# A change to a kernel

A Trainium2 kernel in Tile. Each change is traced through the code before it is run; then its result is given, and at the end why.

## The inputs

From the reference program:

~~~python
D_MODEL = 1024
BATCH = 1
SEQ = 256
DEPTH = 1
D_MIX = D_MODEL
HEAD_DIM = 64
NSA_HEADS = 8
NSA_KV_HEADS = 2
NSA_WIDTH = NSA_HEADS * HEAD_DIM
KV_W = NSA_KV_HEADS * HEAD_DIM
CONV_GROUPS = 8
CONV_WIDTH = D_MIX - NSA_WIDTH
CONV_K = 3
CMP_BLK = 32
CMP_STRIDE = 16
SEL_BLK = 64
SEL_TOPN = 8
WINDOW = 512
Q_BLK = 64
FORCE_SCORE = 1e4
REL_BUCKETS = 32
REL_MAX_DIST = 128
PEER_HEADS = 8
PEER_NKEYS = 128
PEER_EXPERTS = PEER_NKEYS * PEER_NKEYS
PEER_QDIM = 128
PEER_TOPK = 16
PEER_CHUNK = 128
EPS = 1e-6
IN_SIZES = (NSA_WIDTH, KV_W, KV_W, KV_W, KV_W, KV_W, KV_W, NSA_HEADS * 3,
            CONV_WIDTH, CONV_WIDTH, CONV_WIDTH)
IN_COLS = sum(IN_SIZES)
SPLIT_POINTS = tuple(int(v) for v in np.cumsum(IN_SIZES)[:-1])
ATT_HEADS = 8
ATT_HEAD_DIM = 128
ATT_WIDTH = ATT_HEADS * ATT_HEAD_DIM
MOBA_BLOCK = 256
MOBA_TOPK = 3
Q_CHUNK = 128
ROPE_THETA = 500000.0
ROPE_DIM = ATT_HEAD_DIM // 4
GDN_HEADS = 8
GDN_KDIM = 128
GDN_VDIM = 128
GDN_KWIDTH = GDN_HEADS * GDN_KDIM
def setup_inputs(seed=0):
    out = dict(first_inputs(seed))
    for name, value in second_inputs(seed + 1).items():
        if name != "x":
            out[name + "_2"] = value
    return out
def setup_inputs(seed=0):
    import zlib
    import numpy as np
    out = dict(_drawn_inputs(seed))
    spreads = {}
    factors = {'ln_ffn_g': 2.837, 'cmp_pe_k': 8.0, 'norm_attn_g': 3.153, 'norm_conv_g': 3.226}
    for name, (base, spread) in spreads.items():
        noise = np.random.default_rng([zlib.crc32(name.encode()), seed]).standard_normal(out[name].shape)
        drawn = base * np.exp(spread * noise) if base else spread * noise
        out[name] = __import__('jax').numpy.asarray(drawn.astype(out[name].dtype))
    for name, factor in factors.items():
        out[name] = (out[name] * factor).astype(out[name].dtype)
    return out
~~~

## The kernel

This version passes the check below. Parts that the changes do not touch are left out, as marked.

~~~python
import numpy as np
from contextlib import ExitStack
import concourse.bass as bass
import concourse.tile as tile
from concourse import mybir
from concourse._compat import with_exitstack
F32 = mybir.dt.float32
F32R = mybir.dt.float32r
F16 = mybir.dt.float16
I32 = mybir.dt.int32
U32 = mybir.dt.uint32
AF = mybir.ActivationFunctionType
ALU = mybir.AluOpType
AX = mybir.AxisListType
PSUM = bass.MemoryType.PSUM
EPS = 1e-6
NEG = -1e30
class Loads:
    def __init__(self, eng, pool, order, ahead, tag):
        self.eng, self.pool, self.order, self.n, self.tag = eng, pool, order, ahead, tag
        self.loaded = self.used = 0
        self.cap = len(order)
        self.t = {}
    def fill(self):
        while self.loaded < min(self.used + self.n, self.cap):
            t = self.pool.tile([128, 1024], F32, tag=self.tag, name=self.tag)
            self.eng.dma_start(t, self.order[self.loaded])
            self.t[self.loaded] = t
            self.loaded += 1
    def next(self):
        self.fill()
        t = self.t.pop(self.used)
        self.used += 1
        return t
class Splits:
    def __init__(self, nc, loads, pool, ahead):
        self.nc, self.loads, self.pool, self.n = nc, loads, pool, ahead
        self.eng = nc.vector
        self.cut = self.used = 0
        self.hl = {}
        self.part = None
        self.alt = {}
    def upper(self, n=3):
        if self.part is None and self.cut < min(self.used + n, len(self.loads.order)):
            t = self.loads.next()
            h, l = self.alt[self.cut]() if self.cut in self.alt else [self.pool.tile([128, 1024], F32R, tag=n, name=n) for n in ("wh", "wl")]
            self.nc.scalar.copy(h, t)
            self.part = t, h, l
    def fill(self, n=None):
        n = self.n if n is None else n
        while self.cut < min(self.used + n, len(self.loads.order)):
            self.upper(n)
            t, h, l = self.part
            self.eng.tensor_tensor(l, t, h.bitcast(F32), op=ALU.subtract)
            self.hl[self.cut] = (h, l)
            self.cut += 1
            self.part = None
            self.loads.fill()
    def take(self, n):
        self.fill(n)
        r = [self.hl.pop(self.used + i) for i in range(n)]
        self.used += n
        return r
    def next(self):
        self.fill(1)
        r = self.hl.pop(self.used)
        self.used += 1
        self.fill()
        return r
class Robin:
    def __init__(self, width):
        self.active, self.queue, self.width = [], [], width
    def add(self, gen):
        self.queue.append(gen)
    def step(self):
        if self.queue and len(self.active) < self.width:
            self.active.append(self.queue.pop(0))
        for g in list(self.active):
            try:
                next(g)
            except StopIteration:
                self.active.remove(g)
        return bool(self.active or self.queue)
    def drain(self):
        while self.step():
            pass
def split3(nc, out, pairs, mid=None):
    n = len(pairs)
    for i, ((wh, wl), (xh, xl)) in enumerate(pairs):
        if mid is not None:
            mid(i)
        nc.tensor.matmul(out, lhsT=wh, rhs=xh, start=(i == 0), stop=False)
        nc.tensor.matmul(out, lhsT=wh, rhs=xl, start=False, stop=False)
        nc.tensor.matmul(out, lhsT=wl, rhs=xh, start=False, stop=(i == n - 1))
@with_exitstack
def tile_block(ctx, tc, a, VEC, out):
    nc = tc.nc
    V, S, P, T = nc.vector, nc.scalar, nc.gpsimd, nc.tensor
    ctx.enter_context(tc.manual_schedule())
    const = ctx.enter_context(tc.tile_pool(reuse_waits="tile", name="const", bufs=1))
    raw = ctx.enter_context(tc.tile_pool(reuse_waits="tile", name="raw", bufs=4))
    spl = ctx.enter_context(tc.tile_pool(reuse_waits="tile", name="spl", bufs=3))
    act = ctx.enter_context(tc.tile_pool(reuse_waits="tile", name="act", bufs=1))
    mmp = ctx.enter_context(tc.tile_pool(reuse_waits="tile", name="mmp", bufs=2, space=PSUM))
    xT = act.tile([128, 8, 256], F32, name="xT")
    vec = const.tile([128, a["vec"].shape[1]], F32, name="vec")
    blobs = {"vec": vec}
    def vc(name, i=0, n=None):
        b, o, w = VEC[name]
        return blobs[b][:, o + i:o + i + (w - i if n is None else n)]
    cn = vc
    ones = const.tile([128, 128], F32, name="ones")
    epst = const.tile([128, 1], F32, name="epst")
    V.memset(ones, 1.0)
    V.memset(epst, EPS)
    hH = act.tile([128, 8, 256], F32R, name="hH")
    hL = act.tile([128, 8, 256], F32R, name="hL")
    modT = const.tile([128, 48], F32, name="modT")
# ... lines 119 to 121 left out
    nsa = ph1.enter_context(tc.tile_pool(reuse_waits="tile", name="nsa", bufs=1))
    n2 = ph1.enter_context(tc.tile_pool(reuse_waits="tile", name="n2", bufs=2))
    mp = ExitStack()
    modp = mp.enter_context(tc.tile_pool(reuse_waits="tile", name="modp", bufs=1))
    modr = mp.enter_context(tc.tile_pool(reuse_waits="tile", name="modr", bufs=8))
    crow = modp.tile([1, 1024], F32, name="crow")
# ... lines 128 to 136 left out
    cb_ = modp.tile([128, 1024], F32, name="cb_")
    def warm(ps, n):
        for _ in range(n):
            T.matmul(ps[:, 0:128], lhsT=ones, rhs=ones, start=True, stop=True)
    for i in range(2):
        ps = mmp.tile([128, 512], F32, tag="mm", name="cps_")
# ... lines 143 to 145 left out
    def col_sums(ps, sq, first, last):
        for tt in range(2):
            T.matmul(ps[:, tt:tt + 1], lhsT=sq[:, 128 * tt:128 * tt + 128], rhs=ones[:, 0:1], start=first and tt == 0, stop=last,
                     skip_group_check=True)
    def spread(out, r, dg):
        for tt in range(2):
            V.tensor_scalar(dg[:, tt], cn("ident"), r[:, tt:tt + 1], None, op0=ALU.mult)
        T.matmul(out, lhsT=ones, rhs=dg.rearrange("p t k -> p (t k)"), start=True, stop=True)
    def rstd(ps, n, out):
        r = n2.tile([128, 2], F32, tag="rcol", name="rcol")
        S.activation(r, ps, AF.Sqrt, bias=epst, scale=1.0 / n)
        V.reciprocal(r, r)
        spread(out, r, n2.tile([128, 2, 128], F32, tag="rs", name="dg", bufs=1))
    def mod_col():
        if m1.used == 48:
            return
        u = ordr[m1.used]
        t = m1.next()
        V.tensor_tensor_reduce(t, t, cb_, 1.0, 0.0, ALU.mult, ALU.add, modT[:, u:u + 1])
        m1.fill()
    kall = nsa.tile([128, 528], F32, name="kall")
    zc = nsa.tile([128, 4, 258], F32, name="zc")
    vrep = nsa.tile([16, 128], F32, name="vrep")
    for t in (kall, zc, vrep):
        V.memset(t, 0.0)
    pooled = []
    def pool_mod():
        u = ordr[m1.used]
        m1.n = 0
        t = m1.next()
        P.tensor_tensor(t, t, cb_, op=ALU.mult)
        pooled.append((t, u))
    def sum_mod():
        t, u = pooled.pop(0)
        S.activation(t, t, AF.Copy, accum_out=modT[:, u:u + 1])
        m1.n = 8 - len(pooled)
        m1.fill()
    A1 = const.tile([128, 8], F32, name="A1")
    A2 = const.tile([128, 8], F32, name="A2")
    b1p = const.tile([128, 8], F32, name="b1p")
    sq = nsa.tile([128, 8, 256], F32, tag="sq", name="sq")
    xr = nsa.tile([128, 8, 256], F32, tag="xr", name="xr")
    nsav = nsa.tile([128, a["nsav"].shape[1]], F32, name="nsav")
    blobs["nsav"] = nsav
    cw1 = nsa.tile([128, 2, 16, 64], F32, tag="cw1", name="cw1")
    bias = nsa.tile([128, 8, 256], F32, name="bias")
    S.activation(sq, xT, AF.Square)
    V.tensor_scalar(b1p, vc("bmod", 8, 8), 1.0, None, op0=ALU.add)
    ps = mmp.tile([128, 256], F32, tag="mm", name="ss")
    warm(ps, 6)
    for k in range(8):
        col_sums(ps, sq[:, k], k == 0, k == 7)
    def spare():
        t = nsa.tile([128, 2, 1024], F32R, tag="cw1", name="wx")
        return t[:, 0], t[:, 1]
    ws.alt[2] = spare
    w1.n = 0
    ws.eng = P
    ws.fill(2)
    ws.eng = V
    ws.fill(3)
    mod_col()
    mod_col()
    pb = mmp.tile([128, 256], F32, tag="mm", name="rbc")
    rs = n2.tile([128, 256], F32, tag="aff2", name="rs", bufs=1)
    rstd(ps[:, 0:2], 1024, pb)
    S.copy(rs, pb)
    for k in range(2):
        P.tensor_tensor(xr[:, k], xT[:, k], rs, op=ALU.mult)
    for k in range(8):
        while m1.used < 2 * k + 2:
            mod_col()
        V.tensor_scalar(A1[:, k:k + 1], modT[:, 8 + k:9 + k], b1p[:, k:k + 1], vc("lnmix", k, 1), op0=ALU.add, op1=ALU.mult)
        V.tensor_tensor(modT[:, k:k + 1], modT[:, k:k + 1], vc("bmod", k, 1), op=ALU.add)
        t = n2.tile([128, 256], F32, tag="aff", name="aff")
        S.activation(t, xr[:, k], AF.Identity, bias=modT[:, k:k + 1], scale=A1[:, k:k + 1])
        S.copy(hH[:, k], t)
        (V if k == 7 else P).tensor_tensor(hL[:, k], t, hH[:, k].bitcast(F32), op=ALU.subtract)
        if k < 6:
            P.tensor_tensor(xr[:, k + 2], xT[:, k + 2], rs, op=ALU.mult)
    w1.n = 4
    w1.fill()
    hooks, marks = [], {3, 7}
    def half_way(i):
        if i in marks:
            for f in hooks:
                f()
    def unit_T(parts=None, ps=None):
        H, L = ws.next()
        ps = mmp.tile([128, 256], F32, tag="mm", name="pj") if ps is None else ps
        split3(nc, ps, [((H[:, 128 * k:128 * k + 128], L[:, 128 * k:128 * k + 128]), x) for k, x in enumerate(parts or h_parts)], half_way)
        return ps
    def units_T(outs, parts, between=None, order=None):
        hl = ws.take(len(outs))
        for k in order or range(8):
            xh, xl = parts[k]
            if between is not None:
                between(k)
            for ps, (H, L) in zip(outs, hl):
                wh, wl = H[:, 128 * k:128 * k + 128], L[:, 128 * k:128 * k + 128]
                T.matmul(ps, lhsT=wh, rhs=xh, start=(k == (order or [0])[0]), stop=False)
                T.matmul(ps, lhsT=wh, rhs=xl, start=False, stop=False)
                T.matmul(ps, lhsT=wl, rhs=xh, start=False, stop=(k == (order or [7])[-1]))
        ws.fill(1)
    h_parts = [(hH[:, k], hL[:, k]) for k in range(8)]
    kcT = nsa.tile([128, 2, 256], F32, name="kcT")
    qT = nsa.tile([128, 4, 256], F32, name="qT")
    vN = nsa.tile([128, 2, 256], F32, name="vN")
    gT = nsa.tile([24, 256], F32, name="gT")
    gN = nsa.tile([128, 2, 24], F32, name="gN")
    oc = nsa.tile([128, 4, 256], F32, name="oc")
    oa = nsa.tile([128, 4, 256], F32, name="oa")
    sqcm = nsa.tile([128, 8, 256], F32, tag="sq", name="sqcm")
    sqc, sqm = sqcm[:, 0:4], sqcm[:, 4:8]
    px = ph1.enter_context(tc.tile_pool(reuse_waits="tile", name="px", bufs=2, space=PSUM))
    def proj():
        o2 = [mmp.tile([128, 256], F32, tag="mm", name="pj") for _ in range(2)] + [px.tile([128, 256], F32, tag="o", name="pj")]
        scr = px.tile([128, 128], F32, tag="t", name="scr")
        units_T(o2, h_parts, lambda k: warm(scr, 12 if k == 0 else 5 if k > 1 else 0))
        for i in range(2):
            S.copy(kcT[:, i], o2[i])
        yield
        S.activation(gT, o2[2][0:24], AF.Tanh, scale=0.5)
        yield
        for m in range(4):
            S.activation(qT[:, m], unit_T(), AF.Copy, scale=0.125)
            if m == 2:
                for tt in range(2):
                    pt = px.tile([128, 24], F32, tag="s1", name="pg", bufs=1)
                    T.transpose(pt, gT[:, 128 * tt:128 * tt + 128], cn("ident")[0:24, 0:24])
                    V.tensor_scalar(gN[:, tt], pt, 0.5, 0.5, op0=ALU.mult, op1=ALU.add)
            yield
        for i in range(2):
            S.copy(kall[:, 256 * i:256 * i + 256], unit_T())
            yield
        ps = [px.tile([128, 256], F32, tag=t, name="pv", bufs=1) for t in ("s1", "s0")]
        for u in range(2):
            H, L = ws.next()
            for tt in range(2):
                s = slice(128 * tt, 128 * tt + 128)
                for kk in range(4):
                    k = 4 * u + kk
                    cs = slice(256 * kk, 256 * kk + 256)
                    T.matmul(ps[tt], lhsT=hH[:, k, s], rhs=H[:, cs], start=(k == 0), stop=False)
                    T.matmul(ps[tt], lhsT=hH[:, k, s], rhs=L[:, cs], start=False, stop=False)
                    T.matmul(ps[tt], lhsT=hL[:, k, s], rhs=H[:, cs], start=False, stop=(k == 7))
                half_way(3 + 4 * tt)
            if u == 1:
                for tt in range(2):
                    S.copy(vN[:, tt], ps[tt])
            yield
        for i in range(4):
            ccs = n2.tile([128, 256], F32, tag="cc", name="cc")
            S.copy(ccs, unit_T())
            yield
            V.tensor_tensor(zc[:, i, 2:258], unit_T(), ccs, op=ALU.mult)
            yield
            y = n2.tile([128, 256], F32, tag="y", name="y")
            w = lambda j: vc("convw", 3 * i + j, 1)
            V.tensor_scalar(y, zc[:, i, 2:258], w(2), None, op0=ALU.mult)
            V.scalar_tensor_tensor(y, zc[:, i, 1:257], w(1), y, ALU.mult, ALU.add)
            V.scalar_tensor_tensor(y, zc[:, i, 0:256], w(0), y, ALU.mult, ALU.add)
            V.tensor_tensor(oc[:, i], unit_T(), y, op=ALU.mult)
            yield
            S.activation(sqc[:, i], oc[:, i], AF.Square)
    kcmp = kall[:, 512:528]
    PcT = nsa.tile([128, 2, 128], F32, name="PcT")
    Vbd = nsa.tile([128, 4, 128], F32, name="Vbd")
    def compress():
        for i, (w2, pen) in enumerate((("wk2", "pek"), ("wv2", "pev"))):
            blk = n2.tile([128, 2, 16, 15], F32, tag="blk", name="blk")
            for g in range(2):
                src = kcT[64 * g:64 * g + 64, i]
                for u in range(2):
                    win = bass.AP(tensor=src.tensor, offset=src.offset + u, ap=[src.ap[0], [2, 16], [16, 15]])
                    pe = vc(pen)[64 * g:64 * g + 64, u:32:2]
                    V.tensor_tensor(blk[64 * u:64 * u + 64, g], win, pe.unsqueeze(2).to_broadcast([64, 16, 15]), op=ALU.add)
                yield
            ps = px.tile([64, 2, 16], F32, tag="t", name="cps")
            for j in range(16):
                T.matmul(ps[:, :, 0:15], lhsT=cw1[:, i, j], rhs=blk[:, :, j], start=(j == 0), stop=(j == 15))
            yield
            gl = n2.tile([128, 16], F32, tag="gl", name="gl")
            for g in range(2):
                S.activation(gl[64 * g:64 * g + 64, 0:15], ps[:, g, 0:15], AF.Gelu_apprx_tanh)
            yield
            if i == 0:
                p2 = px.tile([128, 16], F32, tag="t", name="cp2")
                T.matmul(p2[:, 0:15], lhsT=vc(w2), rhs=gl[:, 0:15], start=True, stop=True)
                yield
                V.tensor_copy(kcmp[:, 0:15], p2[:, 0:15])
            else:
                p2 = px.tile([16, 128], F32, tag="t", name="cp3")
                T.matmul(p2[0:15], lhsT=gl[:, 0:15], rhs=vc(w2), start=True, stop=True)
                yield
                V.tensor_copy(vrep[0:15], p2[0:15])
                p3 = px.tile([128, 128], F32, tag="t", name="cp4")
                T.matmul(p3, lhsT=cn("rep")[0:16], rhs=vrep, start=True, stop=True)
                yield
                V.tensor_tensor(Vbd, cn("hm").rearrange("p (m c) -> p m c", m=4), p3.unsqueeze(1).to_broadcast([128, 4, 128]), op=ALU.mult)
    def cmp_attn():
        while units[0] < 6:
            yield
        for tt in range(2):
            ps = [px.tile([128, 4, 16], F32, tag="t", name="sc") for _ in range(2)]
            for h in range(8):
                p0 = 64 * (h // 4)
                T.matmul(ps[h // 4][:, h % 4], lhsT=qT[p0:p0 + 64, h % 4, 128 * tt:128 * tt + 128], rhs=kcmp[p0:p0 + 64],
                         start=True, stop=True)
            if tt == 0:
                start_heads()
            yield
            e = n2.tile([128, 8, 16], F32, tag="ce", name="ce")
            m = n2.tile([128, 8, 1], F32, tag="cm", name="cm")
            for g in range(2):
                V.tensor_tensor(e[:, 4 * g:4 * g + 4], ps[g], vc("cbias", 128 * tt + 64 * g, 64).rearrange("p (h n) -> p h n", h=4), op=ALU.add)
            V.tensor_reduce(m, e, axis=AX.X, op=ALU.max)
            V.tensor_tensor(e, e, m.to_broadcast([128, 8, 16]), op=ALU.subtract)
            S.activation(e, e, AF.Exp)
            yield
            V.tensor_reduce(m, e, axis=AX.X, op=ALU.add)
            V.reciprocal(m, m)
            V.scalar_tensor_tensor(m, gN[:, tt].rearrange("p (h b) -> p h b", b=3)[:, :, 0:1], cn("rowm")[:, tt:tt + 1], m, ALU.mult, ALU.mult)
            V.tensor_tensor(e, e, m.to_broadcast([128, 8, 16]), op=ALU.mult)
            pt = px.tile([128, 128], F32, tag="o", name="ct")
            T.transpose(pt, e.rearrange("p h n -> p (h n)"), cn("ident"))
            yield
            S.copy(PcT[:, tt], pt)
    ops = {}
    def head(h):
        m, g = h % 4, h // 4
        p0 = 64 * g
        while units[0] < 8:
            yield
        s1 = px.tile([128, 512], F32, tag="s1", name="s1", bufs=1)
        s0 = px.tile([128, 256], F32, tag="s0", name="s0", bufs=1)
        ks = kall[p0:p0 + 64, 0:512]
        T.matmul(s1, lhsT=qT[p0:p0 + 64, m, 128:256], rhs=ks, start=True, stop=True)
        T.matmul(s0, lhsT=qT[p0:p0 + 64, m, 0:128], rhs=ks.rearrange("p (b k) -> p b k", b=2)[:, :, 0:128], start=True, stop=True)
        yield
        e1 = n2.tile([128, 2, 256], F32, tag="e1", name="e1")
        e0 = n2.tile([128, 2, 128], F32, tag="e0", name="e0")
        mx = n2.tile([128, 4], F32, tag="mx", name="mx")
        sm = n2.tile([128, 4], F32, tag="sm", name="sm")
        for b in range(2):
            V.tensor_tensor_reduce(e0[:, b], s0[:, 128 * b:128 * b + 128], bias[:, h, 128:256], 1.0, NEG, ALU.add, ALU.max, mx[:, b:b + 1])
            V.tensor_tensor_reduce(e1[:, b], s1[:, 256 * b:256 * b + 256], bias[:, h], 1.0, NEG, ALU.add, ALU.max, mx[:, 2 + b:3 + b])
        V.tensor_scalar(mx, mx, -1.0, None, op0=ALU.mult)
        marked["scores"] += 1
        yield
        for b in range(2):
            S.activation(e0[:, b], e0[:, b], AF.Exp, bias=mx[:, b:b + 1], accum_out=sm[:, b:b + 1])
            S.activation(e1[:, b], e1[:, b], AF.Exp, bias=mx[:, 2 + b:3 + b], accum_out=sm[:, 2 + b:3 + b])
        yield
        V.reciprocal(sm, sm)
        V.tensor_tensor(sm.rearrange("p (t b) -> p t b", t=2), sm.rearrange("p (t b) -> p t b", t=2), gN[:, :, 3 * h + 1:3 * h + 3], op=ALU.mult)
        for b in range(2):
            V.tensor_scalar(e0[:, b], e0[:, b], sm[:, b:b + 1], None, op0=ALU.mult)
            V.tensor_scalar(e1[:, b], e1[:, b], sm[:, 2 + b:3 + b], None, op0=ALU.mult)
        yield
        t0 = px.tile([128, 2, 256], F32, tag="t", name="t0")
        t1 = px.tile([128, 2, 128], F32, tag="t", name="t1")
        for b in range(2):
            T.transpose(t0[:, b, 0:128], e0[:, b], cn("ident"))
            T.transpose(t0[:, b, 128:256], e1[:, b, 0:128], cn("ident"))
            T.transpose(t1[:, b], e1[:, b, 128:256], cn("ident"))
        yield
        p0t = n2.tile([128, 2, 256], F32, tag="p0", name="p0t")
        p1t = n2.tile([128, 2, 128], F32, tag="p1", name="p1t")
        S.copy(p0t, t0)
        V.tensor_copy(p1t, t1)
        marked["copies"] += 1
        yield
        if g == 0:
            ops[m] = px.tile([128, 256], F32, tag="o", name="ops")
            T.matmul(ops[m], lhsT=Vbd[:, m], rhs=PcT.rearrange("p t k -> p (t k)"), start=True, stop=False, skip_group_check=True)
        o = ops[m]
        for b in range(2):
            vs = lambda kt: vN[:, kt, 128 * b + 64 * g:128 * b + 64 * g + 64]
            last = (b == 1 and g == 1)
            T.matmul(o[p0:p0 + 64], lhsT=vs(0), rhs=p0t[:, b], start=False, stop=False, skip_group_check=True)
            T.matmul(o[p0:p0 + 64, 128:256], lhsT=vs(1), rhs=p1t[:, b], start=False, stop=last, skip_group_check=True)
        yield
        if g == 1:
            S.copy(oa[:, m], ops.pop(m))
            S.activation(sqm[:, m], oa[:, m], AF.Square)
    marked = {"scores": 0, "copies": 0, "heads": 0}
    mix = {}
    def counted(g):
        yield from g
        marked["heads"] += 1
    def norm_conv():
        while marked["scores"] < 8:
            yield
        ps = px.tile([128, 256], F32, tag="s0", name="ss", bufs=1)
        for i in range(4):
            col_sums(ps, sqc[:, i], i == 0, i == 3)
        yield
        while marked["copies"] < 8:
            yield
        S.activation(dum, epst, AF.Sqrt)
        ssa[0] = px.tile([128, 256], F32, tag="o", name="ssa")
        for i in range(3):
            col_sums(ssa[0], sqm[:, i], i == 0, False)
        r = px.tile([128, 256], F32, tag="s1", name="rc", bufs=1)
        rstd(ps[:, 0:2], 512, r)
        sum_mod()
        sum_mod()
        yield
        yield from halves(oc, 4, r, [(hH[:, k], hL[:, k]) for k in range(4, 8)])
    def halves(src, k0, r, hl):
        last = None
        for k in range(5):
            if k < 4:
                t = n2.tile([128, 256], F32, tag="aff", name="aff")
                V.scalar_tensor_tensor(t, src[:, k], vc("nmix", k0 + k, 1), r, ALU.mult, ALU.mult)
                S.copy(hl[k][0], t)
            if last is not None:
                V.tensor_tensor(hl[k - 1][1], last, hl[k - 1][0].bitcast(F32), op=ALU.subtract)
            last = t
            yield
    ssa = [None]
    dum = const.tile([128, 1], F32, name="dum")
    rr = Robin(1)
    def start_heads():
        marks.clear()
        marks.update((3, 7))
        rr.width = 3
        for m in range(4):
            rr.add(counted(head(m)))
            rr.add(counted(head(m + 4)))
    def beside():
        rr.step()
        units[1] += 1
        if units[0] > 9 and m1.used < 34 and (units[1] % 2 == 0 or units[0] < 14):
            mod_col()
    units = [0, 0]
    hooks.append(beside)
    for _ in proj():
        units[0] += 1
        n = units[0]
        if n == 1:
            nc.sync.dma_start(nsav, a["nsav"])
            for i in range(2):
                nc.sync.dma_start(cw1[:, i], a["cw1"][i])
            nc.sync.dma_start(bias, a["rbias"])
        if n == 3:
            marks.clear()
            marks.update((3, 7))
            rr.add(compress())
            rr.add(cmp_attn())
        if n == 5:
            m1.cap = 48
            m1.fill()
        if n == 8:
            ws.eng = P
    rr.active.append(norm_conv())
    ws.fill(3)
    for _ in range(6):
        pool_mod()
    while marked["heads"] < 8:
        rr.step()
    rr.drain()
    hooks.clear()
    ahl = nsa.tile([128, 2, 4, 256], F32R, tag="xr", name="ahl")
    col_sums(ssa[0], sqm[:, 3], False, True)
    ra = px.tile([128, 256], F32, tag="s0", name="ra", bufs=1)
    rstd(ssa[0][:, 0:2], 512, ra)
    sum_mod()
    sum_mod()
    parts = [(ahl[:, 0, k], ahl[:, 1, k]) for k in range(4)]
    for _ in halves(oa, 0, ra, parts):
        pass
    parts += [(hH[:, k], hL[:, k]) for k in range(4, 8)]
    ws.alt[ws.used + 3] = spare
    sq2 = nsa.tile([128, 8, 256], F32, tag="sq", name="sq2")
    banks = [(mmp, "mm", None), (mmp, "mm", None), (px, "s1", 1), (px, "t", None), (px, "t", None)]
    def bank(k):
        p, tag, b = banks[k % 5]
        return p.tile([128, 256], F32, tag=tag, name="pj", **({"bufs": b} if b else {}))
    o8 = [bank(k) for k in range(3)]
    units_T(o8, parts, None, [4, 5, 6, 7, 0, 1, 2, 3])
    ss2 = px.tile([128, 256], F32, tag="o", name="ss2")
    sum_mod()
    sum_mod()
    for k in range(8):
        if 3 <= k + 2 < 8:
            o8.append(unit_T(parts, bank(k + 2)))
        V.tensor_tensor(modT[:, 16 + k:17 + k], modT[:, 16 + k:17 + k], vc("bmod", 16 + k, 1), op=ALU.add)
        V.scalar_tensor_tensor(xT[:, k], o8[k], modT[:, 16 + k:17 + k], xT[:, k], ALU.mult, ALU.add)
        S.activation(sq2[:, k], xT[:, k], AF.Square)
        if k > 1:
            col_sums(ss2, sq2[:, k - 2], k == 2, False)
        while m1.used < min(36 + 2 * k, 48):
            mod_col()
    col_sums(ss2, sq2[:, 6], False, False)
    V.tensor_tensor(modT[:, 24:48], modT[:, 24:48], vc("bmod", 24, 24), op=ALU.add)
    V.scalar_tensor_tensor(A2, modT[:, 32:40], 1.0, vc("lnffn"), ALU.add, ALU.mult)
    col_sums(ss2, sq2[:, 7], False, True)
    rs2 = px.tile([128, 256], F32, tag="s0", name="rs2", bufs=1)
    rstd(ss2[:, 0:2], 1024, rs2)
    warm(px.tile([128, 128], F32, tag="o", name="scr"), 0)
    prev = None
    for k in range(9):
        if k < 8:
            t = n2.tile([128, 256], F32, tag="aff", name="aff")
            V.scalar_tensor_tensor(t, xT[:, k], A2[:, k:k + 1], rs2, ALU.mult, ALU.mult)
            S.activation(hH[:, k], t, AF.Identity, bias=modT[:, 24 + k:25 + k])
        if prev is not None:
            V.scalar_tensor_tensor(hL[:, k - 1], prev, modT[:, 23 + k:24 + k], hH[:, k - 1].bitcast(F32), ALU.add, ALU.subtract)
        prev = t
    q2 = [mmp.tile([128, 256], F32, tag="mm", name="pj") for _ in range(2)]
    units_T(q2, h_parts)
    mp.close()
    ph1.close()
    NK = 128
    NA = 29
    HALF = 64
    GS = 1024.0
    NA_SEG = [16 // (i + 1) for i in range(8)]
    SEG = [sum(NA_SEG[:i]) for i in range(9)]
    NC = SEG[8] + 8
    pe_ = ExitStack()
    ou = ExitStack()
    pk_p = pe_.enter_context(tc.tile_pool(reuse_waits="tile", name="pk_p", bufs=1))
    actp = pe_.enter_context(tc.tile_pool(reuse_waits="tile", name="actp", bufs=NA + 1))
    dsp = ctx.enter_context(tc.tile_pool(name="dsp", bufs=1, space=bass.MemoryType.DRAM))
    dact = dsp.tile([HALF - NA, 128, 256], F32, name="dact")
    wp = pe_.enter_context(tc.tile_pool(reuse_waits="tile", name="wp", bufs=2))
    gps = pe_.enter_context(tc.tile_pool(reuse_waits="tile", name="gps", bufs=2, space=PSUM))
    G = pk_p.tile([128, HALF, 256], F32, name="G")
    iT = pk_p.tile([128, 2, 256], F16, name="iT")
    gB = pk_p.tile([128, 2, 256], F16, name="gB")
    iota2 = pk_p.tile([128, 128, 2], F16, name="iota2")
    V.tensor_copy(iota2, cn("iota").unsqueeze(2).to_broadcast([128, 128, 2]))
    ro = ExitStack()
    rp1 = ro.enter_context(tc.tile_pool(reuse_waits="tile", name="rp1", bufs=1))
    rp2 = ro.enter_context(tc.tile_pool(reuse_waits="tile", name="rp2", bufs=2))
    rps = ro.enter_context(tc.tile_pool(reuse_waits="tile", name="rps", bufs=1, space=PSUM))
    pk = [actp.tile([128, 2, 128], F32, tag="act", name="pk") for _ in range(4)]
    qp = [actp.tile([128, 256], F32, tag="act", name="qp") for _ in range(8)]
    for i in range(4):
        nc.sync.dma_start(pk[i], a["pk"][:, 256 * i:256 * i + 256].rearrange("p (h k) -> p h k", h=2))
    pu = [a["pu"][j] for j in range(NK)]
    pv = [a["pv"][j] for j in range(NK)]
    seq = []
    for half in range(2):
        j0 = half * HALF
        ahead = NA if half else HALF
        seq += [("u", j0 + j) for j in range(ahead)]
        seq.append(("g", half))
        for j in range(HALF):
            seq.append(("v", j0 + j))
            if ahead + j < HALF:
                seq.append(("u", j0 + ahead + j))
    ul = Loads(nc.sync, raw, [pu[j] if k == "u" else pv[j] for k, j in seq if k != "g"], 4, "raw")
    us = Splits(nc, ul, spl, 2)
    for h in range(2):
        S.copy(qp[h], q2[h])
    us.eng = V
    for h in range(2, 8):
        if h == 7:
            us.fill(1)
        ps = unit_T()
        if h == 7:
            us.fill(2)
        S.copy(qp[h], ps)
    scs = {}
    def scores(tt):
        ts_ = slice(128 * tt, 128 * tt + 128)
        for p in range(2):
            for hh in range(2):
                ps = rps.tile([128, 4, 128], F32, tag=f"sc{p}{hh}", name="rsc")
                for h4 in range(4):
                    h = 4 * hh + h4
                    T.matmul(ps[:, h4], lhsT=qp[h][64 * p:64 * p + 64, ts_], rhs=pk[h // 2][64 * p:64 * p + 64, h % 2], start=True, stop=True)
                    scs[tt, h, p] = ps[:, h4]
    def top16(chains, n):
        wks = [rp2.tile([128, n], F32, tag="wk", name="wk") for _ in chains]
        for (s, v, x) in chains:
            V.max(v[:, 0:8], s)
        for (s, v, x) in chains:
            V.max_index(x[:, 0:8], v[:, 0:8], s)
        for (s, v, x), wk in zip(chains, wks):
            V.match_replace(wk, v[:, 0:8], s, NEG)
        for (s, v, x), wk in zip(chains, wks):
            V.max(v[:, 8:16], wk)
        for (s, v, x), wk in zip(chains, wks):
            V.max_index(x[:, 8:16], v[:, 8:16], wk)
    def routing(tt):
        ts_ = slice(128 * tt, 128 * tt + 128)
        v16 = rp1.tile([128, 8, 2, 16], F32, tag="v16", name="v16")
        ix = rp1.tile([128, 8, 2, 16], U32, tag="ix", name="ix")
        for h in range(8):
            top16([(scs[tt, h, p], v16[:, h, p], ix[:, h, p]) for p in range(2)], 128)
            yield 2.0, 0.0
        if tt == 0:
            scores(1)
        xf = rp1.tile([128, 8, 2, 16], F32, tag="xf", name="xf")
        V.tensor_copy(xf, ix)
        V.tensor_scalar(xf[:, :, 0], xf[:, :, 0], 128.0, None, op0=ALU.mult)
        yield 0.4, 0.0
        cs = rp1.tile([128, 8, NC], F32, tag="cs", name="cs")
        ce = rp1.tile([128, 8, NC], F32, tag="ce", name="ce")
        for dst, src in ((cs, v16), (ce, xf)):
            for i in range(8):
                n = NA_SEG[i]
                V.tensor_tensor(dst[:, :, SEG[i]:SEG[i] + n], src[:, :, 1, 0:n], src[:, :, 0, i:i + 1].to_broadcast([128, 8, n]), op=ALU.add)
            V.tensor_tensor(dst[:, :, SEG[8]:NC], src[:, :, 0, 8:16], src[:, :, 1, 0:1].to_broadcast([128, 8, 8]), op=ALU.add)
            yield 1.0, 0.0
        tv = rp1.tile([128, 8, 16], F32, tag="tv", name="tv")
        tx = rp1.tile([128, 8, 16], U32, tag="tx", name="tx")
        txf = rp1.tile([128, 8, 16], F32, tag="txf", name="txf")
        for h in range(0, 8, 2):
            top16([(cs[:, i], tv[:, i], tx[:, i]) for i in (h, h + 1)], NC)
            yield 1.3, 0.0
        V.tensor_copy(txf, tx)
        gt = rp1.tile([128, 8, 16], F32, tag="gt", name="gt")
        sm = rp1.tile([128, 8, 1], F32, tag="sm", name="sm")
        V.tensor_tensor(gt, tv, tv[:, :, 0:1].to_broadcast([128, 8, 16]), op=ALU.subtract)
        yield 0.4, 0.0
        ev = rp1.tile([128, 8, 16], F32, tag="ev", name="ev")
        eqs = []
        for h in range(8):
            eq = rp2.tile([128, 16, NC], F32, tag="eq", name="eq")
            V.tensor_tensor(eq, cn("iota")[:, 0:NC].unsqueeze(1).to_broadcast([128, 16, NC]),
                            txf[:, h].unsqueeze(2).to_broadcast([128, 16, NC]), op=ALU.is_equal)
            P.tensor_tensor(eq, eq, ce[:, h].unsqueeze(1).to_broadcast([128, 16, NC]), op=ALU.mult)
            if h == 0:
                S.activation(gt, gt, AF.Exp)
            eqs.append(eq)
            yield 0.9, 1.85
            if h:
                V.tensor_reduce(ev[:, h - 1], eqs.pop(0), axis=AX.X, op=ALU.add)
                yield 0.9, 0.0
        V.tensor_reduce(sm, gt, axis=AX.X, op=ALU.add)
        V.reciprocal(sm, sm)
        V.tensor_tensor(gt, gt, sm.to_broadcast([128, 8, 16]), op=ALU.mult)
        yield 0.6, 0.0
        V.tensor_reduce(ev[:, 7], eqs.pop(0), axis=AX.X, op=ALU.add)
        yield 0.9, 0.0
        yield 0.3, 0.0
        pe = gps.tile([128, 128], F32, tag="g", name="pe")
        pg = gps.tile([128, 128], F32, tag="g", name="pg")
# ... lines 690 to 692 left out
        ei = rp1.tile([128, 128], I32, tag="ei", name="ei")
        e2 = rp1.tile([128, 2, 128], I32, tag="e2", name="e2")
# ... lines 695 to 698 left out
        r1 = rp1.tile([128, 128], F32, tag="r1", name="r1")
# ... lines 700 to 703 left out
    def gates(half, tt):
        built = made = None
        for b in range(18):
# ... lines 707 to 709 left out
            if built is not None:
                A8, Bk, t0 = built
                ps = gps.tile([128, 8, HALF], F32, tag="g", name="gp")
# ... lines 713 to 716 left out
            if b < 16:
                t0 = 128 * tt + 8 * b
                A8 = wp.tile([128, 4, 128, 2], F16, tag="A8", name="A8")
                B8 = wp.tile([128, 4, HALF, 2], F16, tag="B8", name="B8")
                Bk = wp.tile([128, 2, 4, HALF, 2], F16, tag="Bk", name="Bk")
                def bc(x, n):
                    return x[:, t0:t0 + 8].rearrange("p (q b) -> p q b", b=2).unsqueeze(2).to_broadcast([128, 4, n, 2])
# ... lines 724 to 729 left out
    def aux0():
        scores(0)
        yield 0.1, 0.0
        for tt in range(2):
            yield from routing(tt)
            yield from gates(0, tt)
    def aux1():
        for tt in range(2):
            yield from gates(1, tt)
    acts, wgt, wts = {}, {}, {}
    def gated(j):
        w = wp2.tile([128, 256], F32, tag="w", name="w")
        V.tensor_tensor(w, acts.pop(j), G[:, j % HALF], op=ALU.mult)
        wgt[j] = w
    def parts(j):
        w = wgt.pop(j)
        wh = wp2.tile([128, 256], F32R, tag="whh", name="whh")
        wl = wp2.tile([128, 256], F32R, tag="wll", name="wll")
        S.copy(wh, w)
        V.tensor_tensor(wl, w, wh.bitcast(F32), op=ALU.subtract)
        wts[j] = (wh, wl)
    clk = dict(pe=0.0, dve=0.0, pool=0.0)
    state = dict(aux=aux0())
    def run_aux():
        while state["aux"] is not None and clk["dve"] < clk["pe"] + SLACK:
            c = next(state["aux"], None)
            if c is None:
                state["aux"] = None
                break
            now = clk["pe"]
            clk["dve"] = max(clk["dve"], now) + c[0]
            if c[1]:
                clk["pool"] = max(clk["pool"], now, clk["dve"]) + c[1]
    def mid_aux(i):
        if i != 4:
            return
        clk["pe"] += 1.31
        run_aux()
    def pick():
        now = clk["pe"]
        if state["aux"] is not None and max(clk["pool"], now) + 2.35 <= now + AHEAD:
            clk["pool"] = max(clk["pool"], now) + 2.35
            return P
        clk["dve"] = max(clk["dve"], now) + 1.14
        return V
    SLACK, AHEAD = 1.0, 4.0
    for kind, j in seq:
        if kind == "u":
            us.eng = pick()
            H, L = us.next()
            ps = mmp.tile([128, 256], F32, tag="mm", name="au")
            split3(nc, ps, [((H[:, 128 * k:128 * k + 128], L[:, 128 * k:128 * k + 128]), x) for k, x in enumerate(h_parts)], mid_aux)
            if NA <= j < HALF:
                t = wp.tile([128, 256], F32, tag="out", name="aout", bufs=3)
                S.activation(t, ps, AF.Gelu_apprx_tanh)
                nc.scalar.dma_start(dact[j - NA], t)
            else:
                t = actp.tile([128, 256], F32, tag="act", name="act")
# ... lines 788 to 791 left out
        elif kind == "g":
# ... lines 793 to 795 left out
            if j == 0:
                ro.close()
                wp2 = pe_.enter_context(tc.tile_pool(reuse_waits="tile", name="wp2", bufs=2))
                outp = ou.enter_context(tc.tile_pool(reuse_waits="tile", name="outp", bufs=1, space=PSUM, side="right"))
                po = [outp.tile([128, 2, 256], F32, name=f"po{i}") for i in range(4)]
        else:
# ... lines 802 to 810 left out
            if j + NA < HALF:
                acts[j + NA] = actp.tile([128, 256], F32, tag="act", name="act")
                nc.sync.dma_start(acts[j + NA], dact[j])
            wh, wl = wts.pop(j)
            H, L = us.next()
# ... lines 816 to 825 left out
    b2 = ctx.enter_context(tc.tile_pool(reuse_waits="tile", name="b2", bufs=1))
    ring = ctx.enter_context(tc.tile_pool(reuse_waits="tile", name="ring", bufs=1))
    def big(name, i, dt=F32):
        return ring.tile([128, 2048], dt, tag=f"big{i}", name=name)
    def heads(t):
        return t.rearrange("p (h t) -> p h t", h=8)
    w3 = ctx.enter_context(tc.tile_pool(reuse_waits="tile", name="w3", bufs=2))
    blk2 = b2.tile([128, a["blk2"].shape[1]], F32, name="blk2")
# ... lines 834 to 838 left out
    wpre = b2.tile([128, 8], F32, name="wpre")
# ... lines 840 to 842 left out
    nmp = nm.enter_context(tc.tile_pool(reuse_waits="tile", name="nmp", bufs=3))
    S.activation(dum, epst, AF.Sqrt)
    sA = mmp.tile([128, 256], F32, tag="mm", name="sA")
    sB = mmp.tile([128, 256], F32, tag="mm", name="sB")
    for k in range(8):
        V.scalar_tensor_tensor(xT[:, k], po[k // 2][:, k % 2], modT[:, 40 + k:41 + k], xT[:, k], ALU.mult, ALU.add)
        q1 = nmp.tile([128, 256], F32, tag="q1", name="q1")
        q2 = nmp.tile([128, 256], F32, tag="q2", name="q2")
# ... lines 851 to 855 left out
    qs = ctx.enter_context(tc.tile_pool(reuse_waits="tile", name="qs", bufs=2, space=PSUM))
    r1 = b2.tile([128, 256], F32, name="r1")
    r12 = nmp.tile([128, 256], F32, tag="r12", name="r12", bufs=1)
# ... lines 859 to 865 left out
    for k in range(8):
        t = nmp.tile([128, 256], F32, tag="aff", name="aff")
# ... lines 868 to 875 left out
    TU = ring.tile([128, 8, 2, 2, 128], F32, tag="TU", name="TU")
    Tm, Um = TU[:, :, :, 0], TU[:, :, :, 1]
    bv = big("bv", 6).rearrange("p (h t d) -> p h t d", h=8, t=2)
    R = b2.tile([128, 256], F32, name="R")
    RC = b2.tile([128, 2, 128], F32, name="RC")
    bC = b2.tile([128, 2, 32], F32, name="bC")
    MA = b2.tile([128, 8, 2, 384], F32, name="MA")
    se = ExitStack()
    sep = se.enter_context(tc.tile_pool(reuse_waits="tile", name="sep", bufs=1))
    sel = sep.tile([128, 24, 128], F32R, name="sel")
    RH = sep.tile([128, 256], F32R, name="RH")
    RL = sep.tile([128, 256], F32R, name="RL")
# ... lines 888 to 890 left out
    dsc = ctx.enter_context(tc.tile_pool(name="dsc", bufs=1, space=bass.MemoryType.DRAM))
    dM = dsc.tile([16, 128, 128], F32, name="dM")
    dT = dsc.tile([128, 2, 256], F32, name="dT")
    small = ExitStack()
    sp = small.enter_context(tc.tile_pool(reuse_waits="tile", name="sp", bufs=1))
    rows = lambda nm: sp.tile([8, 256], F32, name=nm)
    x_, u_, z_, z2, p_ = [rows(n) for n in ("x_", "u_", "z_", "z2", "p_")]
    bT = sp.tile([64, 256], F32, name="bT")
    ea = sp.tile([8, 1], F32, name="ea")
# ... lines 900 to 927 left out
        for tt in range(2):
            s = slice(128 * tt, 128 * tt + 128)
            V.tensor_tensor_scan(R[0:8, s], ones[0:8], p_[:, s], 0.0, ALU.mult, ALU.add)
    ssq = qs.tile([128, 256], F32, tag="a", name="ssq")
    def conv_unit(ch):
        ps = unit_T()
        w = lambda j: vc("convw2", 4 * ch + j, 1)
        y = w3.tile([128, 256], F32, tag="y", name="y", bufs=3)
        S.activation(y, ps, AF.Copy, scale=w(3))
        for j in (2, 1, 0):
            d = 3 - j
            V.scalar_tensor_tensor(y[:, d:256], ps[:, 0:256 - d], w(j), y[:, d:256], ALU.mult, ALU.add)
        ws.upper()
        return y
    late = []
    def silu(dst, y):
        th = w3.tile([128, 256], F32, tag="th", name="th")
        S.activation(th, y, AF.Tanh)
        V.scalar_tensor_tensor(dst, th, 1.0, y, ALU.add, ALU.mult)
    def sum_sq(h, i, z):
        q1 = w3.tile([128, 256], F32, tag="q1", name="q1", bufs=3)
        S.activation(q1, kq[h][:, i], AF.Square)
        late.append(lambda: T.matmul(ssq, lhsT=vc(z, 8 - h, 128), rhs=q1, start=(h == 0 and i == 0), stop=(h == 7 and i == 1)))
    rr_ = sp.tile([128, 256], F32, name="rr_")
    def key_rows():
# ... lines 953 to 961 left out
        for tt in range(2):
            s = slice(128 * tt, 128 * tt + 128)
            pt = qs.tile([128, 192], F32, tag="c", name="pt2")
# ... lines 965 to 969 left out
    def gdn_head(h):
        gb = qs.tile([128, 256], F32, tag="a", name="gb")
        rb = qs.tile([128, 2, 256], F32, tag="b", name="rb")
        s1 = qs.tile([128, 2, 128], F32, tag="a", name="gs1")
        s0 = qs.tile([128, 2, 256], F32, tag="b", name="gs0")
# ... lines 975 to 978 left out
        T.matmul(s0, lhsT=kq[h][:, 0, 0:128], rhs=kq[h], start=True, stop=True)
        yield
        e = sep.tile([128, 3, 128], F32, tag="e", name="e", bufs=2)
        dc = w3.tile([128, 1], F32, tag="dc", name="dc")
# ... lines 983 to 988 left out
        e2 = sep.tile([128, 2, 384], F32, tag="e2", name="e2")
# ... lines 990 to 992 left out
        for c, src, tt in ((0, s0[:, :, 0:128], 0), (1, s1, 1), (2, s0[:, :, 128:256], 0)):
# ... lines 994 to 997 left out
    def v_head(h, vt):
        pt = qs.tile([128, 2, 128], F32, tag="a", name="vt")
        for tt in range(2):
            T.transpose(pt[:, tt], vt[:, 128 * tt:128 * tt + 128], cn("ident"))
        V.tensor_tensor(bv[:, h], pt, bC[:, :, h:h + 1].to_broadcast([128, 2, 128]), op=ALU.mult)
    inv, atp = ExitStack(), ExitStack()
    iv = {}
    def open_inv():
        small.close()
        se.close()
        iv["p"] = inv.enter_context(tc.tile_pool(reuse_waits="tile", name="ivp", bufs=1))
        iv["w"] = inv.enter_context(tc.tile_pool(reuse_waits="tile", name="ivw", bufs=2))
        iv["a"] = atp.enter_context(tc.tile_pool(reuse_waits="tile", name="atp", bufs=2))
    def invert():
        p = iv["p"]
        D_ = p.tile([128, 16, 16], F32, name="D_")
        TT = p.tile([128, 2, 16, 16], F32, name="TT")
        pr_ = p.tile([128, 256], F32, name="pr_")
# ... lines 1016 to 1038 left out
        def blocks(l, q):
            cl = iv["w"].tile([128, 2, 2, 128], F32, tag="cl", name="cl")
            for i in range(2):
                P.tensor_tensor(cl[:, i], MA[:, 2 * q + i, 0, 0:256].rearrange("p (t d) -> p t d", t=2),
                                vc("lv", 128 * l, 128).unsqueeze(1).to_broadcast([128, 2, 128]), op=ALU.mult)
            return cl
        nxt = blocks(0, 0)
        for l in range(3):
            for q in range(4):
# ... lines 1048 to 1051 left out
                px_ = qs.tile([128, 2, 2, 128], F32, tag="a", name="lx")
# ... lines 1053 to 1055 left out
                xs = iv["w"].tile([128, 2, 2, 128], F32, tag="xs", name="xs")
                S.copy(xs, px_)
                yield
                pu_ = qs.tile([128, 2, 2, 128], F32, tag="b", name="lu")
# ... lines 1060 to 1062 left out
                if l < 2:
                    pt_ = qs.tile([128, 2, 2, 128], F32, tag="b", name="lt")
# ... lines 1065 to 1070 left out
    def gdn_out(h):
        uu = iv["w"].tile([128, 2, 128], F32, tag="uu", name="uu", bufs=3)
        p1 = qs.tile([128, 128], F32, tag="a", name="p1")
# ... lines 1074 to 1077 left out
        p2 = qs.tile([128, 128], F32, tag="b", name="p2")
# ... lines 1079 to 1082 left out
        p3 = qs.tile([128, 128], F32, tag="a", name="p3")
# ... lines 1084 to 1087 left out
        po_ = qs.tile([128, 2, 128], F32, tag="b", name="po_")
# ... lines 1089 to 1093 left out
        for tt in range(2):
            jk = w3.tile([128, 128], F32, tag="jk", name="jk")
            S.activation(jk, bv[:, h, tt], AF.Square, accum_out=gss[:, 2 * h + tt:2 * h + tt + 1])
    gss = b2.tile([128, 16], F32, name="gss")
    def norm_b(h):
# ... lines 1099 to 1102 left out
        for tt in range(2):
            V.tensor_scalar(bv[:, h, tt], bv[:, h, tt], gss[:, 2 * h + tt:2 * h + tt + 1], None, op0=ALU.mult)
        yield
        pt = qs.tile([128, 256], F32, tag="c", name="gt2")
        for tt in range(2):
# ... lines 1108 to 1112 left out
    def rope():
        prev = None
        for g in range(4):
            for x in (qa, ka):
                xs_ = x[0:32, 2 * g:2 * g + 2]
                sw = iv["a"].tile([32, 2, 256], F32, tag="sw", name="sw")
# ... lines 1119 to 1132 left out
    def att_head(h):
        while len(roped) <= h // 2:
            yield
        s = qs.tile([128, 384], F32, tag="c", name="as")
# ... lines 1137 to 1139 left out
        e = iv["a"].tile([128, 384], F32, tag="ae", name="ae", bufs=3)
        mx = w3.tile([128, 4], F32, tag="amx", name="amx", bufs=3)
# ... lines 1142 to 1154 left out
        pt = qs.tile([128, 384], F32, tag="c", name="ap")
# ... lines 1156 to 1158 left out
        pT = iv["a"].tile([128, 384], F32, tag="apT", name="apT")
# ... lines 1160 to 1163 left out
        o = qs.tile([128, 256], F32, tag="c", name="ao")
# ... lines 1165 to 1168 left out
    def two_part(dst, src, hs):
        for h in hs:
            S.activation(dst[0][:, h], src[:, h], AF.Copy, scale=0.5)
            V.scalar_tensor_tensor(dst[1][:, h], src[:, h], 0.5, dst[0][:, h].bitcast(F32), ALU.mult, ALU.subtract)
            yield
    def silu_gate(z):
        ps = unit_T()
        t = w3.tile([128, 256], F32, tag="th", name="th")
        S.activation(t, ps, AF.Tanh, scale=0.5)
        V.scalar_tensor_tensor(z, t, 1.0, ps, ALU.add, ALU.mult)
        ws.upper()
    gd, at, misc = Robin(1), Robin(1), Robin(1)
    pace = [(0, 0, 0), (1, 1, 1)]
    def slot(i=1):
        for r, n in zip((gd, at, misc), pace[i]):
            for _ in range(n):
                r.step()
    hooks.append(lambda: slot(0))
    marks.clear()
    marks.add(4)
    recip1()
    misc.add(decay())
# ... lines 1191 to 1233 left out
    for n in range(2):
        ps = [mmp.tile([128, 512], F32, tag="mm", name="pva") for _ in range(2)]
        for u in range(4):
            H, L = ws.next()
# ... lines 1238 to 1249 left out
        for tt in range(2):
            S.copy(va[:, tt, 512 * n:512 * n + 512], ps[tt])
    at.width = 3
# ... lines 1253 to 1257 left out
    for h in range(9):
        y = conv_unit(16 + h) if h < 8 else None
        if prev is not None:
            vt = w3.tile([128, 256], F32, tag="vt", name="vt")
# ... lines 1262 to 1282 left out
    alp = inv.enter_context(tc.tile_pool(reuse_waits="tile", name="alp", bufs=1))
    aH, aL = heads(big("aH", 4, F32R)), alp.tile([128, 8, 256], F32R, name="aL")
    at.width = 1
# ... lines 1286 to 1289 left out
    def first_out():
        for k in range(8):
            V.scalar_tensor_tensor(xT[:, k], xT[:, k], vc("lnfin", k, 1), r1, ALU.mult, ALU.mult)
            yield
# ... lines 1294 to 1302 left out
    def branch(xh, xl):
        H, L = ws.next()
        ps = mmp.tile([128, 256], F32, tag="mm", name="br")
        split3(nc, ps, [((H[:, 128 * k:128 * k + 128], L[:, 128 * k:128 * k + 128]), (xh[:, k], xl[:, k])) for k in range(8)], half_way)
        return ps
# ... lines 1308 to 1316 left out
    mHL = ring.tile([128, 2, 8, 256], F32R, tag="TU", name="mHL")
    mH, mL = mHL[:, 0], mHL[:, 1]
    x3n = big("x3n", 6).rearrange("p (t d) -> p t d", t=2)
    def transposed():
        for k in range(8):
            pt = qs.tile([128, 2, 128], F32, tag="c", name="xt")
            for tt in range(2):
                T.transpose(pt[:, tt], xT[:, k, 128 * tt:128 * tt + 128], cn("ident"))
            yield
            S.copy(x3n[:, :, 128 * k:128 * k + 128], pt)
            yield
# ... lines 1328 to 1330 left out
    fin = ctx.enter_context(tc.tile_pool(reuse_waits="tile", name="fin", bufs=2))
    postw = fin.tile([128, 1024], F32, name="postw", bufs=1)
    nc.gpsimd.dma_start(postw, bass.AP(tensor=a["postw"].tensor, offset=a["postw"].offset, ap=[[0, 128], [1, 1024]]))
    for k in range(8):
        t = w3.tile([128, 256], F32, tag="y", name="ob", bufs=3)
# ... lines 1336 to 1342 left out
    st = fin.tile([128, 2, 2], F32, name="st")
    rf = fin.tile([128, 2], F32, name="rf")
    pw = {}
    S.activation(dum, epst, AF.Sqrt)
    for n in range(2):
        pf = [qs.tile([128, 512], F32, tag="ab"[n], name="pf") for _ in range(2)]
        ns = slice(512 * n, 512 * n + 512)
        for u in range(4):
            H, L = ws.next()
# ... lines 1352 to 1359 left out
        for tt in range(2):
            jk = fin.tile([128, 512], F32, tag="jk", name="jk")
            S.activation(jk, pf[tt], AF.Square, accum_out=st[:, tt, n:n + 1])
            pw[tt, n] = fin.tile([128, 512], F32, tag=f"pw{tt}{n}", name="pw", bufs=1)
            V.tensor_tensor(pw[tt, n], pf[tt], postw[:, ns], op=ALU.mult)
    for tt in range(2):
# ... lines 1366 to 1373 left out
def _t_unit(w, cols):
    k = w.shape[0] // 128
    n = len(cols)
    u = w[:, cols].reshape(k, 128, n).transpose(1, 0, 2)
    if n < 128:
        u = np.concatenate([u, np.zeros((128, k, 128 - n), w.dtype)], axis=2)
    return u.reshape(128, k * 128)
def _n_units(w, c0, n):
    k = w.shape[0] // 128
    per = 1024 // n
    u = w[:, c0:c0 + n].reshape(k // per, per, 128, n).transpose(0, 2, 1, 3)
    return [u[i].reshape(128, 1024) for i in range(k // per)]
def _col(v):
    return v.reshape(-1, 128).T
def _bucket(dist):
    n = np.maximum(dist, 0)
    lr = np.log(np.maximum(n, 1).astype(np.float32) / np.float32(16)) / np.float32(np.log(128 / 16))
    large = 16 + (lr * np.float32(16)).astype(np.int32)
    return np.where(n < 16, n, np.minimum(large, 31))
VEC = {}
def _vec(blob, parts):
    off = 0
    for name, a in parts:
        VEC[name] = (blob, off, a.shape[1])
        off += a.shape[1]
    return np.concatenate([a.astype(np.float32, copy=False) for _, a in parts], axis=1)
def layout(inp):
    g = {k: np.asarray(v) for k, v in inp.items()}
    f32 = np.float32
    L = {}
# ... lines 1404 to 1436 left out
    def tu(base, i):
        return _t_unit(w2, r(base + 128 * i, base + 128 * i + 128))
# ... lines 1439 to 1452 left out
    def cw1(a):
        return a.reshape(16, 2, 64, 64).transpose(1, 2, 0, 3).reshape(128, 1024)
    L["cw1"] = np.stack([cw1(g["cmp_wk1"][0]), cw1(g["cmp_wv1"][0])])
    z = np.zeros((64, 64), f32)
    def bd(a):
        return np.block([[a, z], [z, a]])
    def pe(a):
        return np.concatenate([a.T, a.T], axis=0)
# ... lines 1461 to 1519 left out
def kernel(**inputs):
    import concourse.bacc as _bacc
    from concourse.bass_utils import run_bass_kernel_spmd as _run
    nc = _bacc.Bacc("TRN2", target_bir_lowering=False, num_devices=1)
    arrays = layout(inputs)
    aps = {n: nc.dram_tensor(n, v.shape, mybir.dt.from_np(v.dtype), kind="ExternalInput").ap() for n, v in arrays.items()}
    out = nc.dram_tensor("out", (256, 1024), F32, kind="ExternalOutput").ap()
    with tile.TileContext(nc) as tc:
        tile_block(tc, aps, VEC, out)
    r = _run(nc, [arrays], core_ids=[0])
    return r.results[0]["out"].reshape(1, 256, 1024)
~~~

## The check

Each version is built for the chip and then run in the instruction-level simulator with its race detector on. The run must end, and the outputs must be finite and agree with the reference within bounds. A version can fail by a data race, a semaphore race, a deadlock, NaN or inf, wrong values, a read of memory that it has not written, or a refusal by the build. The simulator fills memory that was never written with NaN and refuses most reads of bytes that still belong to an earlier tile. Tile gives a tile its slot at its first write; tiles of one tag take their slots in the order in which the code first writes them, while other ready work may be reordered; a deadlock over slots is found when the kernel is built.

## Change 1, to the kernel above

~~~diff
--- before.py
+++ after.py
@@ -352,7 +352,7 @@
                 p0 = 64 * (h // 4)
                 T.matmul(ps[h // 4][:, h % 4], lhsT=qT[p0:p0 + 64, h % 4, 128 * tt:128 * tt + 128], rhs=kcmp[p0:p0 + 64],
                          start=True, stop=True)
-            if tt == 0:
+            if tt == 1:
                 start_heads()
             yield
             e = n2.tile([128, 8, 16], F32, tag="ce", name="ce")
@@ -491,7 +491,7 @@
             nc.sync.dma_start(bias, a["rbias"])
         if n == 3:
             marks.clear()
-            marks.update((3, 7))
+            marks.update((2, 4, 7))
             rr.add(compress())
             rr.add(cmp_attn())
         if n == 5:
~~~

### Trace

1. Hunk 1, in `cmp_attn`: the call to `start_heads()` moves from the `tt == 0` trip to the `tt == 1` trip. It touches `rr.width`, `rr.queue`, `marks`, and through the heads the px tags s1, s0, t and o. Hunk 2, in the loop over `proj()` at `n == 3`: `marks` becomes {2, 4, 7} instead of {3, 7}, so `half_way` fires `beside` three times per `unit_T` until `start_heads` restores {3, 7}.

2. The yields of `proj` number: n=1 kcT, n=2 gT, n=3..6 qT (m=0..3), n=7,8 kall, n=9,10 v units, then three per conv group, 12 in all, so n ends at 22. `units[0]` is raised after the yield, so during m=1 it is 3, during m=3 it is 5, and during the first kall unit it is 6.

3. `rr` has width 1 at n=3. Hooks step `compress` from m=1 on. `compress` steps: for each i, two g yields, one after the cw1 matmuls, one after gelu, then one (i=0) or two (i=1). That is 5 + 6 = 11 yields, and a 12th step ends it. `step` removes the finished generator; `cmp_attn` joins at the next step, the 13th.

4. Steps available with three marks: m=1, m=2, m=3 give 9 steps (units[0] = 3, 4, 5). The kall units give 10..12 (units[0]=6) and 13..15 (units[0]=7). Under {3, 7} there would be 2 per unit: 6, 8, 10, then the v units. Does `compress` read something too early? It reads `kcT`, written at n=1, plus `cw1`, `nsav` data loaded at n=1, and writes `kcmp = kall[:, 512:528]`. None of these depends on later units. Tile orders the reads after the DMA writes.

5. `cmp_attn` first runs at step 13, at mark 2 of the second kall unit, with units[0]=7. The wait `while units[0] < 6` passes at once. It reads `qT[p0:p0 + 64, h % 4, ...]`, complete at n=6, `kcmp`, complete in step 5 of `compress`, and `gN`, written at m=2. `vrep` and `Vbd` were finished by step 12. All are written earlier in program order.

6. Step 13: tt=0 scores, yield. Step 14 (mark 4): e, Exp. Step 15 (mark 7): reduce, transpose into tag o, yield. Next, the v units: `half_way(3 + 4 * tt)` gives i=3 and 7. With marks {2, 4, 7}, i=3 does not fire, and only i=7 fires. Step 16 (u=0, units[0]=8): `S.copy(PcT[:, 0], pt)`, then the tt=1 scores, then `start_heads()`, which resets marks to {3, 7} and adds eight heads at width 3.

7. Does changing `marks` inside `half_way` break iteration? `if i in marks` is a membership test and the loop runs over `hooks`, so mutation is harmless. `step` iterates over `list(self.active)`, and `add` appends to `queue` only.

8. Bank conflict with the v units: `ps = [px.tile(... tag=t, name="pv", bufs=1) for t in ("s1", "s0")]` holds s1 and s0 through n=10. A head's s1 and s0 are first written when `units[0] >= 8`. In the original, when do heads start? Steps 2 per unit: m1..m3 6, kall 10, v 14, so `cmp_attn` began at step 13 in v u=1, at units[0]=9, tt=0. Its heads thus joined at step 14, at i=7 of u=1, tt=1, after the last accumulation matmul.

9. New timing: `start_heads` in step 16, at the end of u=0 (tt=1). u=1 runs with units[0]=9 and marks {3, 7}: step 17 fires at i=3, after the tt=0 matmuls but before the tt=1 ones. In step 17 the queue yields head 0 into active, beside `cmp_attn`. Head 0 passes `while units[0] < 8` and writes a new s1 tile, then s0.

10. Is that fatal? The s1 slot has bufs=1 and belongs to `ps[0]`, whose last reader is `S.copy(vN[:, 0], ps[0])`, written after u=1 ends. s0 belongs to `ps[1]`, whose tt=1, u=1 matmuls come after the hook. Head 0's s1 matmul on TensorE waits for the release of `ps[0]`, which needs that later copy. `tc.manual_schedule()` holds the written order, so the later TensorE matmuls into `ps[1]` stand behind the head's matmul.

11. Does the copy of `ps[0]` itself depend on TensorE work behind the wait? Its last writer is the tt=0, u=1 matmul, which precedes the hook, so s1 alone could clear if ScalarE reaches it. The s0 matmul, however, needs `S.copy(vN[:, 1], ps[1])`, which needs the tt=1, k=4..7 matmuls queued behind it on TensorE. That is a cycle: T s0 matmul → copy of `ps[1]` → T matmul k=7 → T s0 matmul.

12. Recheck of the step count, since all hangs on it. `compress` i=0: g0, g1, matmul, gelu, p2 yield = 5; i=1: g0, g1, matmul, gelu, p2, p3 = 6; end step is the 12th. m=1 is the first unit after n=3. The hooks in `units_T` are `warm`, not `half_way`, so no extra steps. With 9 + 6 = 15 steps by n=8, step 16 at u=0, i=7 stands. The tt=0 trip uses three yields: steps 13, 14, 15; step 16 resumes at the PcT copy and enters tt=1. Confirmed; head 0 then starts at step 17.

13. Remaining effects: `cmp_attn` finishes its tt=1 trip at step 19, before head 0 reads `PcT` at its sixth resumption. `beside` runs `mod_col` only at units[0] > 9, unaffected here. These close.

14. Weighing: the only fault is the head's s1/s0 tiles taken in the middle of the v accumulation, with bufs=1 and an in-order TensorE stream. It holds on every schedule that keeps the written tag order. Reuse waits protect the data, so no race or wrong value comes first. The forecast is a slot deadlock found when the kernel is built.

Verdict before the run: it deadlocks (chance of passing: 4 in 100).

### Result

The version deadlocked.

~~~text
DeadlockException: Deadlock detected!
Tile s0_804 (needed by I-806, InstMatmult from kernel.py::384) is waiting for a slot of tag 's0' (without tag= or offset=, a tile's tag is its name) of pool 'px' (bufs=1); all of that tag's slots are held by pv_736.
Tile raw_845 (needed by I-846, InstDMACopy from kernel.py::27) is waiting for a slot of tag 'raw' (without tag= or offset=, a tile's tag is its name) of pool 'raw' (bufs=4); all of that tag's slots are held by raw_646, raw_684, raw_741, raw_782.
If the tiles on a line above must be live at the same time, raise bufs= for their tag or give some of them another tag.
  line 1527, in kernel: with tile.TileContext(nc) as tc:
~~~

## Trying a fix

Steps 9 to 11 of the trace found it: `s0_804` is head 0's score tile, asked for by I-806, and `pv_736` is the v accumulator holding the single `s0` slot. The `raw` line, four tiles held, follows from that block. `start_heads` must wait for the second v unit.

~~~diff
--- before.py
+++ after.py
@@ -354,4 +354,6 @@
                          start=True, stop=True)
             if tt == 1:
+                while units[0] < 9:
+                    yield
                 start_heads()
             yield
~~~

Step 16 now waits. Marks {2, 4, 7} give the second v unit one hook, after its last matmul; step 17 queues the heads there, and head 0 joins at step 18 in the first conv unit, with both `vN` copies already written. Heads still join one per step, so tags `t` and `e1` stay staggered. Twenty-four conv hooks carry `rr` to step 41, so `head(7)` ends at 42, beside `norm_conv`: the remaining risk. Chance of passing: 88 in 100.

The patched version passed the check.

The pass confirms that the build and every check accept the patched version, which was not run on a chip; it does not show the step counts or test either hunk alone. The patch cures the fault and keeps both hunks. It gives up head 0's entry during the second v unit. "must wait" in the cause is too strong: other places for the wait were not tried. The gate `while units[0] < 8` in `head` still opens before the last v matmul, so by itself it does not protect a caller without the new wait.

## Why change 1 failed

The rule comes from the code and the message: a bufs=1 slot cannot be asked for, in the same in-order stream, ahead of the holder's remaining matmuls. Before the change the hook count alone protected these lines, since it brought head 0 in after the last v matmul; the gate in `head` did not, because it opens while the v tiles are still in use.

On a chip. The build stops while the instructions are being ordered, so no program exists and nothing reaches a chip.

The trace in hindsight. The forecast was right, and by the right cause. Step 11 decided it; its remark that "s1 alone could clear" fits a message that lists s0 and not s1. A false detail stands in step 5: `kcmp`, "complete in step 5 of `compress`". The fifth call ends at the yield after the p2 matmul; `V.tensor_copy(kcmp[:, 0:15], p2[:, 0:15])` runs in the sixth. That is still long before step 13, so nothing rests on it. Step 14 goes too far with "on every schedule that keeps the written tag order": a schedule that issued the remaining matmuls into `ps[1]` before the head's s0 matmul would keep that order and close no cycle. The fault needs the written order on TensorE. The counts 9, 15, 16 and 17 hold on recount. Step 10 took from the name `tc.manual_schedule()` that the written order is kept; the printed code does not define it, and the deadlock agrees. The patched version showed no second fault.

To carry over. When a change alters how often or when interleaved generators are stepped, count the steps to the first write of each tile that must wait for a held slot, and check that no instruction which the holder's release still needs stands behind that write on the same in-order engine.
